# A change to a kernel

A Trainium2 kernel in raw Bass. Each change is traced through the code before it is run; then its result is given, and at the end why.

## The inputs

From the reference program:

~~~python
D_MODEL = 1024
BATCH = 1
SEQ = 512
DEPTH = 1
N_META = 16
N_HEADS = 8
HEAD_DIM = 128
ATTN_WIDTH = N_HEADS * HEAD_DIM
N_IDX_HEADS = 8
IDX_DIM = 64
TOPK_MAX = 256
CONV_WIDTH = D_MODEL
CONV_K = 3
D_FF = ((8 * D_MODEL // 3 + 255) // 256) * 256
Q_BLOCK = 128
EPS = 1e-6
IDX_SCALE = (N_IDX_HEADS ** -0.5) * (IDX_DIM ** -0.5)
_PROJ_SIZES = [ATTN_WIDTH, ATTN_WIDTH, ATTN_WIDTH,
               N_IDX_HEADS * IDX_DIM, IDX_DIM, N_IDX_HEADS,
               CONV_WIDTH, CONV_WIDTH, CONV_WIDTH,
               D_MODEL, D_MODEL]
PROJ_WIDTH = int(sum(_PROJ_SIZES))
PROJ_SPLITS = [int(s) for s in np.cumsum(_PROJ_SIZES)[:-1]]
CHUNK = 64
MIX = D_MODEL
W_LRU = MIX // 2
LRU_BLOCKS = 8
LRU_BW = W_LRU // LRU_BLOCKS
LRU_C = 8.0
CONV_A = 4
SB_HEADS = 4
SB_DH = MIX // 4 // SB_HEADS
SB_W = SB_HEADS * SB_DH
DF_HEADS = 4
DF_DV = MIX // 4 // DF_HEADS
DF_DQK = DF_DV // 2
DF_W = DF_HEADS * DF_DV
D_FF_2 = ((8 * D_MODEL // 3 + 255) // 256) * 256
CONV_FF = 3
def setup_inputs(seed=0):
    out = dict(first_inputs(seed))
    for name, value in second_inputs(seed + 1).items():
        if name != "x":
            out[name + "_2"] = value
    return out
def setup_inputs(seed=0):
    import zlib
    import numpy as np
    out = dict(_drawn_inputs(seed))
    spreads = {}
    factors = {'norm_ffn_g': 3.501,
     'norm1_g_2': 3.212,
     'conv_a_b_2': 8.476,
     'b_rgate_2': 35.903,
     'b_igate_2': 33.338,
     'lam_k1_2': 8.0,
     'subln_g_2': 28.665,
     'norm2_g_2': 11.413,
     'conv_ff_b_2': 23.593,
     'final_g_2': 22.953}
    for name, (base, spread) in spreads.items():
        noise = np.random.default_rng([zlib.crc32(name.encode()), seed]).standard_normal(out[name].shape)
        drawn = base * np.exp(spread * noise) if base else spread * noise
        out[name] = __import__('jax').numpy.asarray(drawn.astype(out[name].dtype))
    for name, factor in factors.items():
        out[name] = (out[name] * factor).astype(out[name].dtype)
    return out
~~~

## The kernel

This version passes the check below. Parts that the changes do not touch are left out, as marked.

~~~python
from contextlib import ExitStack
import numpy as np
import concourse.bass as bass
from concourse import mybir
F32 = mybir.dt.float32
F32R = mybir.dt.float32r
I32 = mybir.dt.int32
ALU = mybir.AluOpType
ACT = mybir.ActivationFunctionType
AX = mybir.AxisListType
P = 128
D = 1024
KC = D // P
T = 512
META = 16
N = T + META
HALF = N // 2
BANK = 512
QB = T // P
HEADS = 8
IDX_HEADS, IDX_DIM = 8, 64
# ... lines 22 to 28 left out
FFC = FF // P
# ... lines 30 to 32 left out
LAM_INIT = 0.8 - 0.6 * float(np.exp(-0.3 * 0))
# ... lines 34 to 45 left out
FIRST, COUNT, OWNER, LETGO = {}, {}, {}, {}
# ... lines 47 to 50 left out
    LETGO[_name] = dict(_n)
# ... lines 52 to 61 left out
DF_UNITS = [(n, b) for n in range(4) for b in range(QB)]
EXT = [META + P * (b + 1) for b in range(QB)]
# ... lines 64 to 67 left out
V_MIX, V_CW, V_FFN, V_FIN, V_N1, V_CAW, V_CAB, V_BR, V_BI, V_LAM, V_N2, V_FIN2, V_ROWS = 0, 8, 32, 40, 48, 56, 72, 76, 80, 84, 88, 96, 104
def two_blocks(nc, x, meta_tokens, norm_mix_g, w_in, w_attn_out, conv_w, w_conv_out, w_out, norm_ffn_g, w_gate,
# ... lines 70 to 72 left out
    with ExitStack() as ctx:
        def sem(name):
            return ctx.enter_context(nc.semaphore(name))
# ... lines 76 to 80 left out
        def place(reg, name, shape, dt=F32):
            nbytes = int(np.prod(shape[1:])) * 4
            t = nc.alloc_sbuf_tensor_at(name, shape, dt, offset=reg[0])
            reg[0] += (nbytes + 31) // 32 * 32
            assert reg[0] <= reg[1], (name, reg)
            return t
        def again(reg, start):
            return [start, reg[1]]
# ... lines 89 to 94 left out
        ident = solo("ident", [P, P])
        ones = solo("ones", [P, P])
        tri = solo("tri", [P, P])
        before = solo("before", [P, P])
        hide = solo("hide", [P, P])
        VEC = solo("VEC", [P, 3, P])
        eps_t = solo("eps_t", [P, 1])
        zero_t = solo("zero_t", [P, 1])
        GF1 = solo("GF1", [P, KC])
# ... lines 104 to 108 left out
        small = solo("small", [P, 128])
        DIST = solo("DIST", [P, T])
        GSUB = solo("GSUB", [P, 64])
        LAMV = solo("LAMV", [P, 4, 32])
        r_a = region(2 * 4 * KC * N)
        a0 = r_a[0]
        AH = place(r_a, "AH", [P, KC, N], F32R)
        AL = place(r_a, "AL", [P, KC, N], F32R)
# ... lines 117 to 129 left out
        XR = place(rb2, "XR", [P, QB, D])
        XM = place(rb2, "XM", [META, D])
        VR = place(rb2, "VR", [P, 3, P])
# ... lines 133 to 141 left out
        QT = place(r_q, "QT", [P, HEADS, T])
# ... lines 143 to 147 left out
        H0 = place(r_x, "H0", [P, KC, N])
# ... lines 149 to 161 left out
        rg2 = again(r_g, g0)
        QI = place(rg2, "QI", [P, 4, T])
        KI = place(rg2, "KI", [P, N])
        WIT = place(rg2, "WIT", [P, N])
        rg3 = again(r_g, g0)
# ... lines 167 to 170 left out
        S = place(r_s, "S", [P, QB, PADS + N])
        rs2 = again(r_s, s0)
        BIAS = place(rs2, "BIAS", [P, T])
        WR = place(rs2, "WR", [P, 2, 4, P])
        R = place(rs2, "R", [P, T])
        r_t = region(4 * (4 * T + QB * 256 + 2 * T + 4 * T))
        t0 = r_t[0]
        SQ = place(r_t, "SQ", [P, 2, N])
# ... lines 179 to 184 stand in the diff
        rt3 = again(r_t, t0)
        LT = place(rt3, "LT", [P, 2, N])
        CT = place(rt3, "CT", [P, 2, T])
        PT = place(rt3, "PT", [P, 2, 5 * P])
        QS = place(rt3, "QS", [P, 2, P])
        YS = place(rt3, "YS", [P, 2, P])
        rt4 = again(r_t, t0)
# ... lines 192 to 194 left out
        rt9 = again(r_t, t0)
# ... lines 196 to 198 left out
        US = place(again(r_t, rt4[0]), "US", [P, 4, T])
        SQT = place(rt4, "SQT", [P, 2, T])
        SS = place(rt4, "SS", [P, T])
        ROOT = place(rt4, "ROOT", [P, T])
        rt5 = again(r_t, t0)
        XC = place(rt5, "XC", [P, 4, T])
        OC = place(rt5, "OC", [P, QB, 256])
        L = place(rt5, "L", [P, 2, 2, T])
        rt6 = again(r_t, rt5[0])
# ... lines 208 to 223 stand in the diff
        h_scratch = nc.dram_tensor("h_scratch", (P, KC, T), F32).ap()
        raw_loaded = [sem(f"raw_loaded{i}") for i in range(RAW_SLOTS)]
        w_hi = sem("w_hi")
        w_ready = sem("w_ready")
        pool_seen = sem("pool_seen")
        dve_seen, act_seen = sem("dve_seen"), sem("act_seen")
        panel_done = sem("panel_done")
# ... lines 231 to 237 stand in the diff
        sq_ready = {n: sem(f"sq_ready_{n}") for n in NORMS}
        ms_added = {n: sem(f"ms_added_{n}") for n in NORMS}
        rt_ready = {n: sem(f"rt_ready_{n}") for n in NORMS}
        rstd_ready = {n: sem(f"rstd_ready_{n}") for n in NORMS}
        normed = {n: sem(f"normed_{n}") for n in NORMS}
        LATE = ["ffn", "n1", "n2", "fin2"]
        ss_added = {n: sem(f"ss_added_{n}") for n in LATE}
# ... lines 245 to 247 left out
        a_hi, a_lo = sem("a_hi"), sem("a_lo")
        b_hi, b_lo = sem("b_hi"), sem("b_lo")
        h_stored, h_loaded = sem("h_stored"), sem("h_loaded")
        ki_ready, ki_twin = sem("ki_ready"), sem("ki_twin")
        wq_done, wq_ready = sem("wq_done"), sem("wq_ready")
        idx_done, relu_done, score_step = sem("idx_done"), sem("relu_done"), sem("score_step")
# ... lines 254 to 261 left out
        small_loaded, wr_cleared = sem("small_loaded"), sem("wr_cleared")
        act_step, dve_step = sem("act_step"), sem("dve_step")
        cl_ready, lam_e, lam_ready, gate_half = sem("cl_ready"), sem("lam_e"), sem("lam_ready"), sem("gate_half")
        lam_sum, cl_exp = sem("lam_sum"), sem("cl_exp")
# ... lines 266 to 277 left out
        block = ctx.enter_context(nc.Block())
        def pick(t, i):
            return t[:, bass.ds(i, 1)].rearrange("p o n -> p (o n)")
        def chunk_of(t, i):
            return t[:, bass.ds(i, 1), 0:T].rearrange("p o n -> p (o n)")
        def cols(ap, w):
            return ap.rearrange("p (a n) -> p a n", a=2) if w == N else ap
        A_USE, B_USE = {}, {}
        for _use, _pieces in ((A_USE, [("mix", KC), ("conv", KC), ("mixed", KC), ("act0", 8), ("act1", 8), ("act2", 6), ("n2", KC)]),
                              (B_USE, [("y", KC), ("ffn", KC), ("n1", KC), ("m2", 7), ("ff0", 8), ("ff1", 8), ("ff2", 6)])):
            _b = 0
            for _n_, _c in _pieces:
                _use[_n_] = _b
                _b += _c
        M2 = {piece: i + 1 for i, piece in enumerate(["lru", "sb0", "sb1", "df0", "df1", "sb2", "sb3"])}
# ... lines 293 to 300 stand in the diff
                k, b = src.shape[0] // P, src.shape[1] // P
                sp.dma_start(RAW[:, slot, 0:k * b].rearrange("p (k b) c -> p k (b c)", b=b),
                             src.rearrange("(k p) c -> p k c", p=P)).then_inc(raw_loaded[slot], 16)
            def run(first, blocks, src):
                with sp.Fori(0, blocks) as i:
                    for j in range(RAW_SLOTS):
                        load((first + j) % RAW_SLOTS, src(i, j), first - RAW_SLOTS + 1 + j + i * RAW_SLOTS)
            def columns(w, c0, width=P):
                return lambda i, j: w[:, bass.ds(i * (4 * width) + (c0 + j * width), width)]
# ... lines 310 to 328 left out
            for name, w in (("co", w_conv_out), ("ao", w_attn_out), ("wo", w_out)):
                run(FIRST[name], 2, columns(w[0], 0))
                if name == "co":
                    sp.wait_ge(h_stored, 16)
                    sp.wait_ge(a_lo, A_USE["conv"] + KC)
                    sp.dma_start(H[:], h_scratch).then_inc(h_loaded, 16)
# ... lines 335 to 351 left out
            for b in range(QB):
                sp.wait_ge(out_ready, b + 1)
                sp.dma_start(out[0, b * P:(b + 1) * P, :], OUT[:, b]).then_inc(stored, 16)
            sp.wait_ge(stored, 16 * QB)
        @block.gpsimd
        def _(pool):
            pool.memset(ident[:], 0.0).then_inc(const_step, 1)
            pool.memset(ones[:], 1.0).then_inc(const_step, 1)
            pool.memset(hide[:], 0.0).then_inc(const_step, 1)
            pool.memset(eps_t[:], EPS).then_inc(const_step, 1)
# ... lines 362 to 372 left out
            def split(slot, w, loaded, used, p):
# ... lines 374 to 379 left out
                nc.gpsimd.tensor_tensor(WL[:, w], RAW[:, slot], WH[:, w].bitcast(F32), ALU.subtract).then_inc(w_ready, 1)
# ... lines 381 to 388 left out
        def _(pe):
            mm = nc.tensor.matmul
            def slot_of(name, i):
                return (FIRST[name] + i) % 2
            def panel(name, i, at, rhs, ready, wide=False, rows=P, kc=KC, half=None, owner=None):
                s = slot_of(name, i)
                rh, rl = rhs
                if half in (None, 0):
                    pe.wait_ge(w_ready, at + (FIRST[name] + 1))
                    who = owner or OWNER[name]
                    if owner is None:
                        pe.wait_ge(freed[who], at + (LETGO[name][who] - 1))
                parts = [(WH, rh), (WH, rl), (WL, rh)]
                last = None
                ks = range(kc) if half is None else range(half * kc // 2, (half + 1) * kc // 2)
                for k in ks:
                    if ready is not None:
                        pe.wait_ge(ready[0], ready[1] + k + 1)
                    for n, (w, a) in enumerate(parts):
                        st, sp_ = k == 0 and n == 0, k == kc - 1 and n == 2
                        if wide:
                            for h in range(2):
                                last = mm(PJ[0:rows, s, h, 0:HALF], w[:, s, k, 0:rows], a[:, k, h * HALF:(h + 1) * HALF], start=st, stop=sp_)
                        else:
                            last = mm(PJ[0:rows, s, 0, 0:T], w[:, s, k, 0:rows], a[:, k, :], start=st, stop=sp_)
                if half in (None, 1):
                    last.then_inc(panel_done, 1)
            def enter(name):
                prev = ORDER[ORDER.index(name) - 1]
                if OWNER[prev] != OWNER[name]:
                    for who in ("act", "dve"):
                        pe.wait_ge(freed[who], LETGO[name][who])
            def stage(name, rhs, ready, lead=None, **kw):
                enter(name)
                first = 0
                if lead:
                    panel(name, 0, 0, rhs, ready, half=0, **kw)
                    lead()
                    panel(name, 0, 0, rhs, ready, half=1, **kw)
                    panel(name, 1, 1, rhs, ready, **kw)
                    first = 1
                with pe.Fori(0, COUNT[name] // 2 - first) as i:
                    for j in range(2):
                        panel(name, j, i * 2 + (2 * first + j), rhs, ready, **kw)
# ... lines 433 to 465 stand in the diff
            pe.wait_ge(freed["act"], LETGO["qi"]["act"])
# ... lines 467 to 488 stand in the diff
                for j in range(2):
                    pe.wait_ge(freed["act"], i * 2 + (LETGO["v"]["act"] + j + 1))
                    pe.wait_ge(v_ready, i * 2 + (j + 1))
                    for t in range(4):
                        nc.tensor.transpose(PX[:, 0, t * P:(t + 1) * P], VTT[:, j, t * P:(t + 1) * P], ident[:])
                    nc.tensor.transpose(PX[0:META, 1, 0:P], VTT[:, j, T:N], ident[:]).then_inc(v_turned, 1)
            stage("cu", a_wide, mix, wide=True)
            stage("cc", a_wide, mix, wide=True)
            enter("gates")
# ... lines 498 to 500 left out
            def qk(i, u):
# ... lines 502 to 505 left out
                last = mm(PX[:, 0, 0:min(EXT[b], BANK)], QS[:, u % 2], head[:, 0:min(EXT[b], BANK)], start=True, stop=True)
# ... lines 507 to 509 left out
            def turn_p(i, u):
# ... lines 511 to 515 left out
                nc.tensor.transpose(TAIL_P[0:META, 0:P], LT[:, u % 2, (b + 1) * P:EXT[b]], ident[:]).then_inc(p_turned, 1)
# ... lines 517 to 524 left out
            def turn_y(i, u):
                pe.wait_ge(ys_ready, i * NU + (u + 2))
                pe.wait_ge(y_ready, i * NU + (u + 1))
                nc.tensor.transpose(TURNED_Y[:, 0:P], YS[:, u % 2], ident[:]).then_inc(y_turned, 1)
# ... lines 529 to 705 left out
            pe.wait_ge(freed["dve"], LETGO["wo2b"]["dve"])
            with pe.Fori(0, COUNT["wo2b"] // 2) as i:
                for j in range(2):
                    slot = slot_of("wo2b", j)
                    pe.wait_ge(freed["dve"], i * 2 + (LETGO["wo2b"]["dve"] - 1 + j))
# ... lines 711 to 716 left out
            for b in range(QB):
                for k in range(KC):
                    pe.wait_ge(normed["fin2"], k + 1)
# ... lines 720 to 724 left out
        def _(act):
# ... lines 726 to 728 left out
            def rows(at, tile, src, n):
                act.dma_start(VR[at:at + n, tile, :], src).then_inc(vec_loaded, 16)
            def flat(v):
                return v.rearrange("o (c p) -> (o c) p", p=P)
            for at, v in ((V_MIX, norm_mix_g), (V_FFN, norm_ffn_g), (V_N1, norm1_g), (V_CAB, conv_a_b), (V_BR, b_rgate),
                          (V_BI, b_igate), (V_LAM, lru_lambda), (V_N2, norm2_g)):
                rows(at, 0, flat(v), v.shape[1] // P)
            for at, v in ((V_FIN, norm_final_g), (V_FIN2, final_g)):
                rows(at, 0, v.rearrange("(c p) -> c p", p=P), KC)
            rows(V_CW, 0, conv_w.rearrange("o j (c p) -> (o j c) p", p=P), 3 * KC)
            rows(V_CAW, 0, conv_a_w.rearrange("o j (c p) -> (o j c) p", p=P), 4 * 4)
            taps = conv_ff_w.rearrange("o j (c p) -> (o j c) p", p=P)
            rows(0, 1, taps[0:4 * FFC], 4 * FFC)
            rows(0, 2, taps[4 * FFC:6 * FFC], 2 * FFC)
            rows(2 * FFC, 2, flat(conv_ff_b), 2 * FFC)
# ... lines 744 to 777 stand in the diff
                act.wait_ge(panel_done, at + (FIRST[name] + 1))
            after("ki", 0)
            go(cols(KI[0:64, :], N), PJ[0:64, 0, :, 0:HALF], ACT.Copy).then_inc(ki_ready, 1)
            go(cols(WIT[64:72, :], N), PJ[64:72, 0, :, 0:HALF], ACT.Copy).then_inc(freed["act"], 1)
            act.wait_ge(ki_ready, 1)
            act.dma_start(KI[64:128, :], KI[0:64, :]).then_inc(ki_twin, 16)
            def copies(name, dst, wide=False):
                with act.Fori(0, COUNT[name] // 2) as i:
                    for j in range(2):
                        s = slot_of(name, j)
                        after(name, i * 2 + j)
                        if wide:
                            go(cols(dst(i * 2 + j), N), PJ[:, s, :, 0:HALF], ACT.Copy).then_inc(freed["act"], 1)
# ... lines 791 to 804 stand in the diff
                    after("v", i * 2 + j)
                    go(cols(VTT[:, j, :], N), PJ[:, slot_of("v", j), :, 0:HALF], ACT.Copy).then_inc(freed["act"], 1)
                for j in range(2):
# ... lines 808 to 813 stand in the diff
            act.wait_ge(h_stored, 16)
            with act.Fori(0, 4) as i:
                def stage_q(u):
                    j, b = units[u]
                    g = i * NU + u
                    if u >= 2:
                        act.wait_ge(qk_done, i * NU + (u - 1))
                    go(QS[:, u % 2], QT[:, bass.ds(i * 2 + j, 1), b * P:(b + 1) * P].rearrange("p o n -> p (o n)"),
                       ACT.Copy, scale=ATT_SCALE).then_inc(qs_ready, 1)
                stage_q(0)
                stage_q(1)
                for s in range(NU + 4):
                    j = s // 2
                    if s % 2 == 1 and j < 6 and j % 3 != 0:
                        act.wait_ge(panel_done, i * 6 + (FIRST["gates"] + j + 1))
                        go(pick(GA if j % 3 == 1 else GB, i * 2 + j // 3), PJ[:, slot_of("gates", j), 0, :],
                           ACT.Tanh, scale=0.5).then_inc(freed["act"], 1)
                    if 0 <= s - 3 < NU:
# ... lines 832 to 834 left out
                        go(QT[:, bass.ds(i * 2 + units[u][0], 1), units[u][1] * P:(units[u][1] + 1) * P].rearrange("p o n -> p (o n)"),
                           TURNED_Y[:, 0:P], ACT.Copy).then_inc(y_ready, 1)
                    if 0 <= s - 1 < NU:
# ... lines 838 to 841 left out
                        go(PT[0:META, u % 2, 4 * P:5 * P], TAIL_P[0:META, 0:P], ACT.Copy).then_inc(pt_ready, 1)
# ... lines 843 to 850 left out
            act.wait_ge(freed["dve"], LETGO["co"]["dve"])
            for k in range(KC):
                go(AH[:, k, 0:T], U[:, k, META:N], ACT.Copy).then_inc(a_hi, 1)
            act.wait_ge(y_ready, 1 + HEADS * QB)
            for k in range(KC):
                go(BH[:, k], QT[:, k], ACT.Copy).then_inc(b_hi, 1)
            act.wait_ge(wr_cleared, 1)
            for g, w in enumerate((w_rgate, w_igate)):
                for r in range(2):
                    act.dma_start(WR[64 * r:64 * r + 64, g, :, 64 * r:64 * r + 64],
                                  w[0].rearrange("(c r) i o -> r i c o", r=2)[r]).then_inc(small_loaded, 16)
            with act.Fori(0, 4) as i:
                for j in range(2):
                    act.wait_ge(mixed_ready, i * 2 + (j + 1))
                    go(AH[:, bass.ds(i * 2 + j, 1), 0:T].rearrange("p o n -> p (o n)"), pick(GB, i * 2 + j), ACT.Copy).then_inc(a_hi, 1)
            def feed(norm_name, stage_name, gain, dst, hi, per=1):
                with act.Fori(0, KC // 2) as i:
                    for j in range(2):
                        c = i * 2 + j
                        if per == 1:
                            act.wait_ge(freed["dve"], c + (LETGO[stage_name]["dve"] + 1))
                        elif j == 0:
                            act.wait_ge(freed["dve"], i + (LETGO[stage_name]["dve"] + 1))
                        if dst is not None:
                            act.sem_inc(act_seen, 1)
                            go(chunk_of(dst, c), pick(H, c), ACT.Identity, bias=zero_t[:], scale=VEC[:, 0, bass.ds(c + gain, 1)]).then_inc(hi, 1)
# ... lines 877 to 911 left out
            def df_step(u):
                if u < len(DF_UNITS):
                    E = (DF_UNITS[u][1] + 1) * P
# ... lines 915 to 923 left out
                if 1 <= u <= len(DF_UNITS):
                    E = (DF_UNITS[u - 1][1] + 1) * P
# ... lines 926 to 963 left out
            def sb_softplus(n):
                act.wait_ge(act_step, 2 * n + 1)
                go(LN[:], LN[:], ACT.Exp, scale=-1.0).then_inc(act_step, 1)
                act.wait_ge(act_step, 2 * n + 2)
                go(LN[:], LN[:], ACT.Ln, bias=ones[:, 0:1]).then_inc(sb_ln, 1)
# ... lines 969 to 975 left out
            go(small[:, 80:96], small[:, 64:80], ACT.Sqrt, bias=eps_t[:], scale=1.0 / 64).then_inc(oc_root, 1)
            sb_z(1)
            sb_softplus(1)
            for n in range(4):
                act.wait_ge(sb_sum, 3 * (n + 1))
                go(Z[:, n % 2], Z[:, n % 2], ACT.Exp).then_inc(sb_w, 1)
                sb_hi(n)
                if n == 1:
                    for c in range(2):
                        act.wait_ge(oc_turned, c + 1)
                        go(BH[:, 6 + c, :], SIDE[c], ACT.Copy).then_inc(b_hi, 1)
# ... lines 987 to 991 left out
            for g, (c0, n) in enumerate(GROUPS):
                name = f"gv{g}"
                with act.Fori(0, n // 2) as i:
                    for j in range(2):
                        q = i * 2 + j
                        for m in range(2):
                            act.wait_ge(freed["dve"], i * 4 + (LETGO[name]["dve"] + 2 * j + m + 1))
                            act.sem_inc(act_seen, 1)
                            go(T1[:, 2 * j + m], US[:, 2 * j + m], ACT.Identity,
                               bias=VEC[:, 2, bass.ds(q + (2 * FFC + FFC * m + c0), 1)],
                               scale=VEC[:, 2, bass.ds(q + (FFC * m + c0), 1)]).then_inc(conv_base, 1)
                            if m == 0:
                                act.wait_ge(taps_done, i * 4 + (2 * c0 + 2 * j + 1))
                                go(SG[:, j], T1[:, 2 * j], ACT.Tanh, scale=0.5).then_inc(tanh_ready, 1)
                        act.wait_ge(ff_step, q + (FFC + c0 + 1))
                        go(pick(BH, q), T2[:, j], ACT.Copy).then_inc(b_hi, 1)
            feed("fin2", "ed2", None, None, None)
            root("fin2")
            for b in range(QB):
                act.wait_ge(out_turned, b + 1)
                go(OUT[:, b], PJ[:, b % 2].rearrange("p a n -> p (a n)"), ACT.Copy).then_inc(out_ready, 1)
        @block.vector
        def _(dve):
            ts, tt, stt = nc.vector.tensor_scalar, nc.vector.tensor_tensor, nc.vector.scalar_tensor_tensor
            for e, credit in ((freed["dve"], CREDIT), (logits_ready, 1), (ys_ready, 1)):
                dve.sem_inc(e, credit)
            steps = [0]
            def step(ins):
                ins.then_inc(dve_step, 1)
                steps[0] += 1
            def settled():
                dve.wait_ge(dve_step, steps[0])
            dve.wait_ge(consts_ready, 5)
# ... lines 1025 to 1088 stand in the diff
                dve.wait_ge(panel_done, at + (FIRST[name] + 1))
            dve.wait_ge(wq_done, 1)
            ts(WQ[:].rearrange("p b h -> p (b h)"), PB6[:, 0:QB * IDX_HEADS], IDX_SCALE, None, ALU.mult).then_inc(wq_ready, 1)
            dve.wait_ge(wq_ready, 1)
            for b in range(QB):
                sc = S[:, b, PADS:PADS + EXT[b]]
                for h in range(IDX_HEADS):
                    n = b * IDX_HEADS + h
                    dve.wait_ge(relu_done, n + 1)
                    if h == 0:
                        ts(sc, RL[:, n % 2, 0:EXT[b]], WQ[:, b, h:h + 1], None, ALU.mult).then_inc(score_step, 1)
                    else:
                        dve.wait_ge(score_step, n)
                        stt(out=sc, in0=RL[:, n % 2, 0:EXT[b]], scalar=WQ[:, b, h:h + 1], in1=sc,
                            op0=ALU.mult, op1=ALU.add).then_inc(score_step, 1)
            dve.wait_ge(score_step, QB * IDX_HEADS)
            for b in range(QB):
                own = S[:, b, PADS + EXT[b] - P:PADS + EXT[b]]
                tt(own, own, hide[:], ALU.add).then_inc(topk_step, 1)
                nc.vector.memset(S[:, b, 0:PADS], SENTINEL).then_inc(topk_step, 1)
            for b in range(QB):
                base = 2 * QB + b * 2 * ROUNDS
                row = S[:, b, 0:PADS + EXT[b]]
# ... lines 1112 to 1116 left out
                    dve.sem_inc(dve_seen, 1)
                    nc.vector.match_replace(row, MX8[:], row, TAKEN).then_inc(topk_step, 1)
            dve.wait_ge(topk_step, 2 * QB * (1 + ROUNDS // 1))
            for b in range(QB):
                m = S[:, b, PADS:PADS + EXT[b]]
                ts(m, m, TAKEN / 1.5, HIDDEN, ALU.is_gt, ALU.mult).then_inc(mask_ready, 1)
            dve.wait_ge(mask_ready, QB)
# ... lines 1124 to 1129 stand in the diff
                    after("cc", i * 2 + j)
                    u = cols(pick(U, i * 2 + j), N)
                    tt(u, u, PJ[:, slot_of("cc", j), :, 0:HALF], ALU.mult).then_inc(freed["dve"], 1)
            dve.wait_ge(mask_ready, 2 * QB)
            dve.wait_ge(freed["dve"], LETGO["gates"]["dve"])
            units = [(j, b) for j in range(2) for b in range(QB)]
            NU = len(units)
            with dve.Fori(0, 4) as i:
                def conv(j):
                    c = i * 2 + j
                    def tap(t):
                        return VEC[:, 0, bass.ds(c + (V_CW + t * KC), 1)]
                    def seen(t):
                        return U[:, bass.ds(c, 1), META - 2 + t:N - 2 + t].rearrange("p o n -> p (o n)")
                    dve.wait_ge(freed["dve"], i * 2 + (LETGO["gates"]["dve"] - 1 + j))
                    ts(CT[:, j], seen(2), tap(2), None, ALU.mult).then_inc(conv_step, 1)
                    for t in (1, 0):
                        dve.wait_ge(conv_step, i * 6 + (3 * j + 2 - t))
                        stt(out=CT[:, j], in0=seen(t), scalar=tap(t), in1=CT[:, j], op0=ALU.mult, op1=ALU.add).then_inc(conv_step, 1)
                for s in range(NU + 2):
                    if s in (1, 7):
# ... lines 1151 to 1153 left out
                        tt(U[:, bass.ds(i * 2 + j, 1), META:N].rearrange("p o n -> p (o n)"), CT[:, j],
                           PJ[:, slot_of("gates", 3 * j), 0, :], ALU.mult).then_inc(freed["dve"], 1)
                    if 0 <= s - 1 < NU:
                        u = s - 1
                        dve.wait_ge(exp_done, i * NU + (u + 1))
                        nc.vector.reciprocal(RINV[:, u % 4:u % 4 + 1], RS[:, u % 2:u % 2 + 1]).then_inc(rinv_ready, 1)
                    if 0 <= s - 2 < NU:
# ... lines 1161 to 1163 left out
                        ts(YS[:, u % 2], PB7[:, 0:P], RINV[:, u % 4:u % 4 + 1], None, ALU.mult).then_inc(ys_ready, 1)
                    if s < NU:
                        b = units[s][1]
                        dve.wait_ge(qk_done, i * NU + (s + 1))
                        tt(LT[:, s % 2, 0:EXT[b]], PX_flat[:, 0:EXT[b]], S[:, b, PADS:PADS + EXT[b]], ALU.add).then_inc(logits_ready, 1)
                        dve.wait_ge(logits_ready, i * NU + (s + 2))
                        nc.vector.tensor_reduce(NMX[:, s % 2:s % 2 + 1], LT[:, s % 2, 0:EXT[b]], AX.X, ALU.max, negate=True).then_inc(max_ready, 1)
                    if s in (0, 5):
                        conv(s // 5)
            for k in range(KC):
                dve.wait_ge(a_hi, A_USE["conv"] + k + 1)
                tt(AL[:, k, 0:T], U[:, k, META:N], AH[:, k, 0:T].bitcast(F32), ALU.subtract).then_inc(a_lo, 1)
            for k in range(KC):
                dve.wait_ge(b_hi, B_USE["y"] + k + 1)
                tt(BL[:, k], QT[:, k], BH[:, k].bitcast(F32), ALU.subtract).then_inc(b_lo, 1)
# ... lines 1179 to 1181 left out
            with dve.Fori(0, 4) as i:
                for j in range(2):
                    after("co", i * 2 + j)
                    g = pick(GB, i * 2 + j)
                    stt(out=g, in0=g, scalar=1.0, in1=PJ[:, slot_of("co", j), 0, :], op0=ALU.add, op1=ALU.mult).then_inc(freed["dve"], 1)
            with dve.Fori(0, 4) as i:
                for j in range(2):
# ... lines 1189 to 1191 left out
                    stt(out=ga, in0=ga, scalar=1.0, in1=PJ[:, slot_of("ao", j), 0, :], op0=ALU.add, op1=ALU.mult).then_inc(freed["dve"], 1)
# ... lines 1193 to 1285 left out
            def df_step(u):
                if u < len(DF_UNITS):
                    n, b = DF_UNITS[u]
                    E = (b + 1) * P
# ... lines 1290 to 1301 left out
                if 1 <= u <= len(DF_UNITS):
                    v = u - 1
                    E = (DF_UNITS[v][1] + 1) * P
# ... lines 1305 to 1485 left out
~~~

## The check

Each version is built for the chip and then run in the instruction-level simulator with its race detector on. The run must end, and the outputs must be finite and agree with the reference within bounds. A version can fail by a data race, a semaphore race, a deadlock, NaN or inf, wrong values, a read of memory that it has not written, or a refusal by the build. The simulator fills memory that was never written with NaN and refuses most reads of bytes that still belong to an earlier tile.

## Change 1, to the kernel above

~~~diff
--- before.py
+++ after.py
@@ -179,6 +179,7 @@
         TN = place(r_t, "TN", [P, 2, N])
         RT = place(r_t, "RT", [P, N])
         RSTD = place(r_t, "RSTD", [P, N])
+        SSM = place(r_t, "SSM", [P, N])
         rt2 = again(r_t, t0)
         RL = place(rt2, "RL", [P, 2, N])
         VTT = place(rt2, "VTT", [P, 2, N])
@@ -208,16 +209,17 @@
         A2 = place(again(r_t, rt5[0]), "A2", [P, 2, T])
         OSQ = place(rt5, "OSQ", [P, QB, 256])
         VT2 = place(rt6, "VT2", [P, 2, T])
-        rt8 = again(r_t, t0)
+        rt8 = again(r_t, t0 + 4 * 10 * T)
         DISTI = place(rt8, "DISTI", [P, T], I32)
         assert top[0] <= nc.sbuf_usable_end, top
         PJ = ctx.enter_context(nc.psum_tensor("PJ", [P, 2, 2, BANK], F32))
         PX = ctx.enter_context(nc.psum_tensor("PX", [P, 2, BANK], F32))
-        PB6 = ctx.enter_context(nc.psum_tensor("PB6", [P, BANK], F32))
-        PB7 = ctx.enter_context(nc.psum_tensor("PB7", [P, BANK], F32))
+        PB = ctx.enter_context(nc.psum_tensor("PB", [P, 2, BANK], F32))
+        PB6, PB7 = PB[:, 0, :], PB[:, 1, :]
+        INDEX_BANKS = [PX[:, :, :].rearrange("p a n -> p (a n)"), PB[:, :, :].rearrange("p a n -> p (a n)")]
         TURNED_Y, TAIL_P = PJ[:, 0, 1, :], PJ[:, 1, 1, :]
-        SB_Z = [PX[:, 0, :], PX[:, 1, :], PB6[:, :]]
-        SB_TAIL = [PB7[:, :], PJ[:, 0, 1, :], PJ[:, 1, 1, :]]
+        SB_Z = [PX[:, 0, :], PX[:, 1, :], PB6]
+        SB_TAIL = [PB7, PJ[:, 0, 1, :], PJ[:, 1, 1, :]]
         SB_OUT = PX[:, 0, :]
         SIDE = [PJ[:, 0, 1, :], PJ[:, 1, 1, :]]
         PX_flat = PX[:, :, :].rearrange("p a n -> p (a n)")
@@ -231,7 +233,8 @@
         freed = {"act": sem("freed_act"), "dve": sem("freed_dve")}
         consts_ready = sem("consts_ready")
         const_step = sem("const_step")
-        x_loaded, meta_loaded, vec_loaded = sem("x_loaded"), sem("meta_loaded"), sem("vec_loaded")
+        x_loaded = [sem(f"x_loaded{h}") for h in range(2)]
+        meta_loaded, vec_loaded, mix_summed = sem("meta_loaded"), sem("vec_loaded"), sem("mix_summed")
         xt_done, h0_ready = sem("xt_done"), sem("h0_ready")
         vec_done, vec_ready = sem("vec_done"), sem("vec_ready")
         NORMS = ["mix", "ffn", "fin", "n1", "n2", "fin2"]
@@ -293,8 +296,11 @@
         M2_PIECES = len(M2)
         @block.sync
         def _(sp):
-            sp.dma_start(XR[:], x[0].rearrange("(t p) d -> p t d", p=P)).then_inc(x_loaded, 16)
             sp.dma_start(XM[:], meta_tokens).then_inc(meta_loaded, 16)
+            for h in range(2):
+                half_d = slice(h * (D // 2), (h + 1) * (D // 2))
+                sp.dma_start(XR[:, :, half_d], x[0].rearrange("(t p) d -> p t d", p=P)[:, :, half_d]).then_inc(x_loaded[h], 16)
+            sp.wait_ge(x_loaded[0], 16)
             def load(slot, src, free):
                 if free is not None:
                     sp.wait_ge(w_ready, free)
@@ -433,33 +439,28 @@
             def late_sum(name):
                 pe.wait_ge(ss_added[name], KC + 2)
                 mm(PX[:, 0, 0:T], ones[:], SS[:], start=True, stop=True).then_inc(ss_summed[name], 1)
-            def norm(name, width):
-                for k in range(KC):
-                    pe.wait_ge(sq_ready[name], k + 1)
-                    if width == N:
-                        mm(PX[:, 0, 0:HALF], ones[:], SQ[:, k % 2, 0:HALF], start=k == 0, stop=k == KC - 1)
-                        last = mm(PX[:, 1, 0:HALF], ones[:], SQ[:, k % 2, HALF:N], start=k == 0, stop=k == KC - 1)
-                    else:
-                        last = mm(PX[:, 0, 0:T], ones[:], SQ[:, k % 2, 0:T], start=k == 0, stop=k == KC - 1)
-                    last.then_inc(ms_added[name], 1)
             a_wide = (AH[:, :, :], AL[:, :, :])
             a_x = (AH[:, :, META:N], AL[:, :, META:N])
             a_t = (AH[:, :, 0:T], AL[:, :, 0:T])
             b_t = (BH[:, :, :], BL[:, :, :])
             pe.wait_ge(consts_ready, 5)
-            pe.wait_ge(vec_loaded, 16 * 15)
-            for t, rows in enumerate((V_ROWS, 88, 88)):
-                last = nc.tensor.transpose(PB6[:, t * P:t * P + rows], VR[0:rows, t, :], ident[0:rows, 0:rows])
-            last.then_inc(vec_done, 1)
-            pe.wait_ge(x_loaded, 16)
             pe.wait_ge(meta_loaded, 16)
             for k in range(KC):
+                if k % (KC // 2) == 0:
+                    pe.wait_ge(x_loaded[k // (KC // 2)], 16)
                 if k >= 2:
                     pe.wait_ge(h0_ready, k - 1)
                 for t in range(QB):
                     nc.tensor.transpose(PJ[:, k % 2, 0, t * P:(t + 1) * P], XR[:, t, k * P:(k + 1) * P], ident[:])
                 nc.tensor.transpose(PJ[:, k % 2, 1, 0:META], XM[:, k * P:(k + 1) * P], ident[0:META, 0:META]).then_inc(xt_done, 1)
-            norm("mix", N)
+            pe.wait_ge(vec_loaded, 16 * 15)
+            for t, rows in enumerate((V_ROWS, 88, 88)):
+                last = nc.tensor.transpose(PB6[:, t * P:t * P + rows], VR[0:rows, t, :], ident[0:rows, 0:rows])
+            last.then_inc(vec_done, 1)
+            pe.wait_ge(ms_added["mix"], KC)
+            for h in range(2):
+                last = mm(PX[:, h, 0:HALF], ones[:], SSM[:, h * HALF:(h + 1) * HALF], start=True, stop=True)
+            last.then_inc(mix_summed, 1)
             mix = (a_lo, A_USE["mix"])
             panel("ki", 0, 0, a_wide, mix, wide=True, rows=IDX_DIM + IDX_HEADS)
             stage("qi", a_x, mix)
@@ -467,22 +468,29 @@
             for b in range(QB):
                 last = nc.tensor.transpose(PB6[:, b * 8:b * 8 + 8], WIT[64:72, META + b * P:META + (b + 1) * P], ident[64:72, 64:72])
             last.then_inc(wq_done, 1)
-            pe.wait_ge(freed["act"], LETGO["q"]["act"])
-            pe.wait_ge(ki_twin, 16)
-            for b in range(QB):
-                for h in range(IDX_HEADS):
-                    n, r = b * IDX_HEADS + h, 64 * (h % 2)
-                    if n >= 2:
-                        pe.wait_ge(relu_done, n - 1)
-                    dst = (PX_flat, PJ[:, 0].rearrange("p a n -> p (a n)"))[n % 2]
-                    lhs = QI[r:r + 64, h // 2, b * P:(b + 1) * P]
-                    last = mm(dst[:, 0:min(EXT[b], BANK)], lhs, KI[r:r + 64, 0:min(EXT[b], BANK)], start=True, stop=True)
-                    if EXT[b] > BANK:
-                        last = mm(dst[:, BANK:EXT[b]], lhs, KI[r:r + 64, BANK:EXT[b]], start=True, stop=True)
-                    last.then_inc(idx_done, 1)
+            def index_product(n):
+                b, h = n // IDX_HEADS, n % IDX_HEADS
+                r = 64 * (h % 2)
+                if n >= 2:
+                    pe.wait_ge(relu_done, n - 1)
+                dst = INDEX_BANKS[n % 2]
+                lhs = QI[r:r + 64, h // 2, b * P:(b + 1) * P]
+                last = mm(dst[:, 0:min(EXT[b], BANK)], lhs, KI[r:r + 64, 0:min(EXT[b], BANK)], start=True, stop=True)
+                if EXT[b] > BANK:
+                    last = mm(dst[:, BANK:EXT[b]], lhs, KI[r:r + 64, BANK:EXT[b]], start=True, stop=True)
+                last.then_inc(idx_done, 1)
+            enter("q")
+            per_half = QB * IDX_HEADS // (2 * COUNT["q"])
+            for h in range(2 * COUNT["q"]):
+                panel("q", h // 2, h // 2, a_x, mix, half=h % 2)
+                if h == 0:
+                    pe.wait_ge(freed["act"], LETGO["q"]["act"])
+                    pe.wait_ge(ki_twin, 16)
+                    pe.wait_ge(wq_ready, 1)
+                for n in range(h * per_half, (h + 1) * per_half):
+                    index_product(n)
+            stage("k", a_wide, mix, wide=True)
             pe.wait_ge(relu_done, QB * IDX_HEADS)
-            stage("q", a_x, mix)
-            stage("k", a_wide, mix, wide=True)
             with pe.Fori(0, 4) as i:
                 for j in range(2):
                     panel("v", j, i * 2 + j, a_wide, mix, wide=True)
@@ -744,34 +752,28 @@
             act.dma_start(GSUB[:], subln_g[0].partition_broadcast(P)).then_inc(small_loaded, 16)
             for n, v in enumerate((lam_q1, lam_k1, lam_q2, lam_k2)):
                 act.dma_start(LAMV[:, n, :], v[0].partition_broadcast(P)).then_inc(small_loaded, 16)
+            def square(k):
+                act.wait_ge(h0_ready, k + 1)
+                if k >= 2:
+                    act.wait_ge(ms_added["mix"], k - 1)
+                go(SQ[:, k % 2], H0[:, k], ACT.Square).then_inc(sq_ready["mix"], 1)
+            for k in range(KC):
+                act.wait_ge(xt_done, k + 1)
+                go(H0[:, k, META:N], PJ[:, k % 2, 0, :], ACT.Copy)
+                go(H0[:, k, 0:META], PJ[:, k % 2, 1, 0:META], ACT.Copy).then_inc(h0_ready, 1)
+                if k >= 1:
+                    square(k - 1)
+            square(KC - 1)
+            act.dma_start(h_scratch, H0[:, :, META:N]).then_inc(h_stored, 16)
             act.wait_ge(vec_done, 1)
             for t, n in enumerate((V_ROWS, 4 * FFC, 4 * FFC)):
                 last = go(VEC[:, t, 0:n], PB6[:, t * P:t * P + n], ACT.Copy)
             last.then_inc(vec_ready, 1)
-            act.wait_ge(cl_ready, 1)
-            go(small[:, 4:8], small[:, 0:4], ACT.Exp, scale=-1.0).then_inc(cl_exp, 1)
-            act.wait_ge(lam_sum, 1)
-            go(small[:, 42:44], small[:, 40:42], ACT.Exp).then_inc(lam_e, 1)
+            act.wait_ge(mix_summed, 1)
+            go(cols(RT[:], N), PX[:, :, 0:HALF], ACT.Sqrt, bias=eps_t[:], scale=1.0 / D).then_inc(rt_ready["mix"], 1)
             for k in range(KC):
-                act.wait_ge(xt_done, k + 1)
-                go(H0[:, k, META:N], PJ[:, k % 2, 0, :], ACT.Copy)
-                go(H0[:, k, 0:META], PJ[:, k % 2, 1, 0:META], ACT.Copy).then_inc(h0_ready, 1)
-            act.wait_ge(h0_ready, KC)
-            act.dma_start(h_scratch, H0[:, :, META:N]).then_inc(h_stored, 16)
-            def norm(name, src, width, src_ready, split, per=1):
-                for k in range(KC):
-                    act.wait_ge(src_ready[0], src_ready[1] + k // per + 1)
-                    if k >= 2:
-                        act.wait_ge(ms_added[name], k - 1)
-                    go(SQ[:, k % 2, 0:width], src[:, k, :], ACT.Square).then_inc(sq_ready[name], 1)
-                act.wait_ge(ms_added[name], KC)
-                ms = PX[:, :, 0:HALF] if width == N else PX[:, 0, 0:T]
-                go(cols(RT[:, 0:width], width), ms, ACT.Sqrt, bias=eps_t[:], scale=1.0 / D).then_inc(rt_ready[name], 1)
-                if split:
-                    for k in range(KC):
-                        act.wait_ge(normed[name], k + 1)
-                        go(AH[:, k, 0:width], TN[:, k % 2, 0:width], ACT.Copy).then_inc(a_hi, 1)
-            norm("mix", H0, N, (h0_ready, 0), True)
+                act.wait_ge(normed["mix"], k + 1)
+                go(AH[:, k], TN[:, k % 2], ACT.Copy).then_inc(a_hi, 1)
             def slot_of(name, i):
                 return (FIRST[name] + i) % 2
             def after(name, at):
@@ -791,14 +793,17 @@
                         else:
                             go(dst(i * 2 + j), PJ[:, s, 0, :], ACT.Copy).then_inc(freed["act"], 1)
             copies("qi", lambda c: pick(QI, c))
-            for n in range(QB * IDX_HEADS):
-                b = n // IDX_HEADS
-                act.wait_ge(idx_done, n + 1)
-                if n >= 2:
-                    act.wait_ge(score_step, n - 1)
-                src = (PX_flat, PJ[:, 0].rearrange("p a n -> p (a n)"))[n % 2]
-                go(RL[:, n % 2, 0:EXT[b]], src[:, 0:EXT[b]], ACT.Relu).then_inc(relu_done, 1)
-            copies("q", lambda c: pick(QT, c))
+            per_half = QB * IDX_HEADS // (2 * COUNT["q"])
+            for h in range(2 * COUNT["q"]):
+                for n in range(h * per_half, (h + 1) * per_half):
+                    E = EXT[n // IDX_HEADS]
+                    act.wait_ge(idx_done, n + 1)
+                    if n >= 2:
+                        act.wait_ge(score_step, n - 1)
+                    go(RL[:, n % 2, 0:E], INDEX_BANKS[n % 2][:, 0:E], ACT.Relu).then_inc(relu_done, 1)
+                if h % 2 == 1:
+                    after("q", h // 2)
+                    go(QT[:, h // 2], PJ[:, slot_of("q", h // 2), 0, :], ACT.Copy).then_inc(freed["act"], 1)
             copies("k", lambda c: pick(KT, c), wide=True)
             with act.Fori(0, 4) as i:
                 for j in range(2):
@@ -808,6 +813,10 @@
                     act.wait_ge(v_turned, i * 2 + (j + 1))
                     go(V[:, 0:4, bass.ds((i * 2 + j) * P, P)], PX[:, 0, :].rearrange("p (t d) -> p t d", t=4), ACT.Copy)
                     go(V[0:META, 4, bass.ds((i * 2 + j) * P, P)], PX[0:META, 1, 0:P], ACT.Copy).then_inc(v_ready, 1)
+            act.wait_ge(cl_ready, 1)
+            go(small[:, 4:8], small[:, 0:4], ACT.Exp, scale=-1.0).then_inc(cl_exp, 1)
+            act.wait_ge(lam_sum, 1)
+            go(small[:, 42:44], small[:, 40:42], ACT.Exp).then_inc(lam_e, 1)
             copies("cu", lambda c: pick(U, c), wide=True)
             units = [(j, b) for j in range(2) for b in range(QB)]
             NU = len(units)
@@ -1025,64 +1034,26 @@
             step(nc.vector.tensor_copy(DIST[:], DISTI[:]))
             settled()
             step(stt(out=DIST[:], in0=DIST[:], scalar=-1.0, in1=DIST[:], op0=ALU.mult, op1=ALU.max))
+            for k in range(KC):
+                dve.wait_ge(sq_ready["mix"], k + 1)
+                if k == 0:
+                    nc.vector.tensor_copy(SSM[:], SQ[:, 0]).then_inc(ms_added["mix"], 1)
+                else:
+                    dve.wait_ge(ms_added["mix"], k)
+                    tt(SSM[:], SSM[:], SQ[:, k % 2], ALU.add).then_inc(ms_added["mix"], 1)
             dve.wait_ge(vec_ready, 1)
-            step(tt(GF1[:], VEC[:, 0, V_FIN:V_FIN + KC], VEC[:, 0, V_N1:V_N1 + KC], ALU.mult))
-            lam = VEC[:, 0, V_LAM:V_LAM + 4]
-            stt(out=small[:, 0:4], in0=lam, scalar=-1.0, in1=lam, op0=ALU.mult, op1=ALU.max).then_inc(cl_ready, 1)
-            dve.wait_ge(small_loaded, 16 * 5)
-            step(tt(LAMV[:, 0, :], LAMV[:, 0, :], LAMV[:, 1, :], ALU.mult))
-            step(tt(LAMV[:, 2, :], LAMV[:, 2, :], LAMV[:, 3, :], ALU.mult))
-            settled()
-            nc.vector.tensor_reduce(small[:, 40:42], LAMV[:, 0:4:2, :], AX.X, ALU.add).then_inc(lam_sum, 1)
-            dve.wait_ge(cl_exp, 1)
-            e, z, z2, q = small[:, 4:8], small[:, 8:12], small[:, 12:16], small[:, 28:32]
-            z = small[:, 32:36]
-            z2 = small[:, 36:40]
-            q = small[:, 8:12]
-            step(ts(q, e, 2.0, None, ALU.add))
-            settled()
-            step(nc.vector.reciprocal(z, q))
-            settled()
-            step(tt(z, z, e, ALU.mult))
-            settled()
-            step(tt(z2, z, z, ALU.mult))
-            settled()
-            step(ts(q, z2, 1.0 / 15, None, ALU.mult))
-            for m in (13, 11, 9, 7, 5, 3):
-                settled()
-                step(stt(out=q, in0=q, scalar=1.0 / m, in1=z2, op0=ALU.add, op1=ALU.mult))
-            settled()
-            step(stt(out=q, in0=q, scalar=1.0, in1=z, op0=ALU.add, op1=ALU.mult))
-            step(ts(small[:, 12:16], lam, -1.0, 0.0, ALU.mult, ALU.max))
-            settled()
-            step(stt(out=q, in0=q, scalar=2.0, in1=small[:, 12:16], op0=ALU.mult, op1=ALU.add))
-            settled()
-            step(ts(small[:, 16:20], q, -4.0, None, ALU.mult))
-            step(ts(small[:, 20:24], q, 4.0, None, ALU.mult))
-            step(ts(small[:, 24:28], VEC[:, 0, V_BR:V_BR + 4], 0.5, None, ALU.mult))
-            step(ts(small[:, 28:32], VEC[:, 0, V_BI:V_BI + 4], 0.5, None, ALU.mult))
-            step(ts(GSUB[:], GSUB[:], 1.0 - LAM_INIT, None, ALU.mult))
-            dve.wait_ge(lam_e, 1)
-            step(tt(small[:, 44:45], small[:, 43:44], small[:, 42:43], ALU.subtract))
-            settled()
-            step(ts(small[:, 44:45], small[:, 44:45], LAM_INIT, None, ALU.subtract))
-            settled()
-            def norm(name, src, gain, width, split):
-                dve.wait_ge(rt_ready[name], 1)
-                nc.vector.reciprocal(RSTD[:, 0:width], RT[:, 0:width]).then_inc(rstd_ready[name], 1)
-                dve.wait_ge(rstd_ready[name], 1)
-                for k in range(KC + 1):
-                    if k < KC:
-                        dst = TN[:, k % 2, 0:width] if split else src[:, k, :]
-                        if split and k >= 2:
-                            dve.wait_ge(a_lo, A_USE[name] + k - 1)
-                        stt(out=dst, in0=src[:, k, :], scalar=VEC[:, 0, gain + k:gain + k + 1], in1=RSTD[:, 0:width],
-                            op0=ALU.mult, op1=ALU.mult).then_inc(normed[name], 1)
-                    if k >= 1 and split:
-                        dve.wait_ge(a_hi, A_USE[name] + k)
-                        tt(AL[:, k - 1, 0:width], TN[:, (k - 1) % 2, 0:width], AH[:, k - 1, 0:width].bitcast(F32),
-                           ALU.subtract).then_inc(a_lo, 1)
-            norm("mix", H0, V_MIX, N, True)
+            dve.wait_ge(rt_ready["mix"], 1)
+            nc.vector.reciprocal(RSTD[:], RT[:]).then_inc(rstd_ready["mix"], 1)
+            dve.wait_ge(rstd_ready["mix"], 1)
+            for k in range(KC + 1):
+                if k < KC:
+                    if k >= 2:
+                        dve.wait_ge(a_lo, A_USE["mix"] + k - 1)
+                    stt(out=TN[:, k % 2], in0=H0[:, k], scalar=VEC[:, 0, V_MIX + k:V_MIX + k + 1], in1=RSTD[:],
+                        op0=ALU.mult, op1=ALU.mult).then_inc(normed["mix"], 1)
+                if k >= 1:
+                    dve.wait_ge(a_hi, A_USE["mix"] + k)
+                    tt(AL[:, k - 1], TN[:, (k - 1) % 2], AH[:, k - 1].bitcast(F32), ALU.subtract).then_inc(a_lo, 1)
             def slot_of(name, i):
                 return (FIRST[name] + i) % 2
             def after(name, at):
@@ -1124,6 +1095,48 @@
             for b in range(QB):
                 own = S[:, b, PADS + EXT[b] - P:PADS + EXT[b]]
                 tt(own, own, hide[:], ALU.min).then_inc(mask_ready, 1)
+            dve.wait_ge(vec_ready, 1)
+            step(tt(GF1[:], VEC[:, 0, V_FIN:V_FIN + KC], VEC[:, 0, V_N1:V_N1 + KC], ALU.mult))
+            lam = VEC[:, 0, V_LAM:V_LAM + 4]
+            stt(out=small[:, 0:4], in0=lam, scalar=-1.0, in1=lam, op0=ALU.mult, op1=ALU.max).then_inc(cl_ready, 1)
+            dve.wait_ge(small_loaded, 16 * 5)
+            step(tt(LAMV[:, 0, :], LAMV[:, 0, :], LAMV[:, 1, :], ALU.mult))
+            step(tt(LAMV[:, 2, :], LAMV[:, 2, :], LAMV[:, 3, :], ALU.mult))
+            settled()
+            nc.vector.tensor_reduce(small[:, 40:42], LAMV[:, 0:4:2, :], AX.X, ALU.add).then_inc(lam_sum, 1)
+            dve.wait_ge(cl_exp, 1)
+            e, z, z2, q = small[:, 4:8], small[:, 8:12], small[:, 12:16], small[:, 28:32]
+            z = small[:, 32:36]
+            z2 = small[:, 36:40]
+            q = small[:, 8:12]
+            step(ts(q, e, 2.0, None, ALU.add))
+            settled()
+            step(nc.vector.reciprocal(z, q))
+            settled()
+            step(tt(z, z, e, ALU.mult))
+            settled()
+            step(tt(z2, z, z, ALU.mult))
+            settled()
+            step(ts(q, z2, 1.0 / 15, None, ALU.mult))
+            for m in (13, 11, 9, 7, 5, 3):
+                settled()
+                step(stt(out=q, in0=q, scalar=1.0 / m, in1=z2, op0=ALU.add, op1=ALU.mult))
+            settled()
+            step(stt(out=q, in0=q, scalar=1.0, in1=z, op0=ALU.add, op1=ALU.mult))
+            step(ts(small[:, 12:16], lam, -1.0, 0.0, ALU.mult, ALU.max))
+            settled()
+            step(stt(out=q, in0=q, scalar=2.0, in1=small[:, 12:16], op0=ALU.mult, op1=ALU.add))
+            settled()
+            step(ts(small[:, 16:20], q, -4.0, None, ALU.mult))
+            step(ts(small[:, 20:24], q, 4.0, None, ALU.mult))
+            step(ts(small[:, 24:28], VEC[:, 0, V_BR:V_BR + 4], 0.5, None, ALU.mult))
+            step(ts(small[:, 28:32], VEC[:, 0, V_BI:V_BI + 4], 0.5, None, ALU.mult))
+            step(ts(GSUB[:], GSUB[:], 1.0 - LAM_INIT, None, ALU.mult))
+            dve.wait_ge(lam_e, 1)
+            step(tt(small[:, 44:45], small[:, 43:44], small[:, 42:43], ALU.subtract))
+            settled()
+            step(ts(small[:, 44:45], small[:, 44:45], LAM_INIT, None, ALU.subtract))
+            settled()
             dve.wait_ge(freed["act"], LETGO["cc"]["act"])
             with dve.Fori(0, 4) as i:
                 for j in range(2):
~~~

### Trace

1. Hunks in order.
 - SSM [P, N] is added after RSTD in `r_t`.
 - DISTI moves to `t0 + 4 * 10 * T`; PB6 and PB7 become the two banks of one tensor PB; INDEX_BANKS is PX and PB.
 - `x_loaded` becomes two semaphores; `mix_summed` is new.
 - SP: XM loads first, then XR in two column halves.
 - PE: `norm` goes; x transposes precede the VEC transposes; one ones-product over SSM replaces eight; index products interleave with half panels of "q".
 - ACT: squares interleave with the H0 copies; the small Exp pair moves after the v copies; relus interleave with the QT copies, reading INDEX_BANKS.
 - DVE: accumulates squares into SSM; the GF1/lambda block moves after the mask.

2. Space in `r_t`: 4 * (2048 + 1024 + 1024 + 2048) = 24576 bytes. SQ takes 0 to 4224, TN to 8448, RT to 10560, RSTD to 12672, SSM to 14784. DISTI takes 20480 to 22528. Could ACT's early squares overwrite DISTI, since nothing now orders `tensor_copy(DIST[:], DISTI[:])` before them? SQ ends at 4224, so the move removes that overlap, and SSM is clear of it too.

3. The first later tiles over SSM: QS lies at 13440 to 14464, PT at 8320 to 13440, YS from 14464. The last reader of SSM is PE's product, which raises `mix_summed`; ACT waits for it before the Sqrt and only later writes PT and QS. DVE's YS write comes after `rt_ready`, which follows `mix_summed`. RL lies over SQ: SQ's last reader is DVE's eighth add, whose `ms_added` 8 PE awaits before the index products that let ACT write RL. Closed.

4. PSUM: PJ takes 4 banks, PX 2, PB 2, in total 8. Each PB half is 2 KiB, so `dst[:, 0:min(EXT[b], BANK)]` and `dst[:, BANK:EXT[b]]` each stay in one bank; EXT is 144, 272, 400, 528. PB6 and PB7 are now views, and the printed uses only slice them or list them, which a view allows.

5. Loading and transposes. PE waits `meta_loaded` 16, then `x_loaded[0]` at k=0 and `x_loaded[1]` at k=4. Chunks 0 to 3 read columns 0 to 511, exactly half 0; 4 to 7 read half 1. Each semaphore has one DMA, so 16 means all landed, as the Trainium skill's DMA page requires. SP's additional `wait_ge(x_loaded[0], 16)` depends on its own DMA only.

6. The start-up ring of PE, ACT and DVE. PE transposes k into PJ[k%2] after `h0_ready` k-1 for k>=2. ACT at k copies twice, raises `h0_ready` to k+1, then squares k-1.
 Square 0 has no SQ wait. Square 2 waits `ms_added` 1, which DVE raises after reading SQ[0]; square 7 waits 6, raised by the add of chunk 5, the earlier holder of slot 1. DVE's k-th add waits `sq_ready` k+1 and its own `ms_added` k, so the read of SSM is fenced.
 Is DVE stuck on something later in ACT? Before this loop it waits only for Pool's constants among printed lines; `vec_ready` now comes after the loop. No cycle.

7. `act.dma_start(h_scratch, H0...)` lost its explicit `wait_ge(h0_ready, KC)`. Can the DMA read an unfinished H0? `square(KC - 1)` contains `act.wait_ge(h0_ready, k + 1)` with value 8, issued before the DMA on the same sequencer. The wait is still there.

8. VEC: 8 + 2 + 1 + 1 + 3 = 15 row loads, matching `16 * 15`. PE transposes into PB6, ACT waits `vec_done`, copies, raises `vec_ready`. PE's next write of PB6 is the wq transposes, after `freed["act"]` from qi copies that follow those VEC copies on ACT. No bank overlap.

9. Sum: `mm(PX[:, h, 0:HALF], ones[:], SSM...)` contracts 128 partitions of fp32, 264 columns, start and stop both true. SSM holds the sum over all eight chunks, so the value equals the old accumulated mean square up to rounding. ACT reads both PX halves after `mix_summed`, raised by the second matmul, and matmuls complete in program order by the Trainium skill's TensorE page. RSTD, TN, AH and AL use the old counts: a_lo k-1 frees TN slot k%2, and each subtraction awaits a_hi k.

10. Index interleave. QT has 8 panels, so 16 halves and `per_half` = 32 / 16 = 2. `panel` with half=0 does k 0 to 3, half=1 does 4 to 7 and raises `panel_done`; start is only at k=0, so accumulation stays open across index products. Those go to PX and PB, never PJ, and their start flags clear other banks only.
 h=0: half panel, `freed["act"]` for all qi copies, `ki_twin`, `wq_ready`, products 0 and 1. Product 1 overwrites PB6, where wq was; DVE's read of it raises `wq_ready`, now awaited. DVE gets there once `wq_done` is up, which PE raised before. Closed.

11. Middle and last trips. Product 2 waits `relu_done` 1 and rewrites PX; product 31 waits 30 and rewrites PB. ACT's relu n waits `score_step` n-1, so DVE has finished RL slot n%2. ACT copies QT[0] after relus 2 and 3; PE's panel 2 at h=4 waits freed at LETGO+1, one q copy, whose products 2 and 3 PE issued at h=1. At h=15 the relus 30, 31 precede copy 7. Both orders agree, so no cycle.
 QT is written while QI, KI, RL and S are live; printed places put them in r_q, r_g, r_t and r_s. Whether something else occupies r_q then is in lines left out.

12. After "k", PE waits `relu_done` 32 before v transposes reuse PX. PB7's later user comes after the same wait. `enter("k")` needs nothing as the copies of both are ACT's.

13. Moved lambda block. DVE raises `cl_ready` and `lam_sum`, then waits `cl_exp`; ACT, after v copies, waits `cl_ready`, then `lam_sum`. The v stage needs nothing from DVE's lambda block. ACT's cu copies follow `lam_e`; DVE's wait for LETGO["cc"]["act"] follows the block. No cycle. `small_loaded` 80 is met by GSUB and four LAMV loads; the WR loads come later on ACT, beyond attention that needs DVE. `settled()` counts steps in trace order, so it stays consistent, and fences DIST too.

14. Removed names: the three `norm` helpers and the scalar `x_loaded`. The printed later norms use `late_sum`, `feed` and `root`. Any other caller would sit in lines left out, and none is printed.

15. Weighing: no printed line fails. The riskiest new access is product 1's write over wq's bank, closed by `pe.wait_ge(wq_ready, 1)`; next is early SQ against DISTI, closed by the new offset. The forecast is a pass.

Verdict before the run: it passes the check (chance of passing: 88 in 100).

### Result

The version passed the check.

## Why change 1 passed

A near version failed with a data race:

~~~text
RaceCondition: Single-core race (core 0)
WRITE(SQ_106) without proper synchronization with prior op READ(DISTI_134) which is DVE instruction #1, but this WRITE is only synchronized with DVE instructions through #0.
Prior Instruction I-7052 : DVE TensorCopy wait:S[consts_ready]>=5 out=[dt.float32@DIST_67_set:[[512, 128], [1, 512]]] in=[dt.int32@DISTI_134_set:[[512, 128], [1, 512]]]  update:S[dve_step]++1
Current Instruction I-5565 : ACT Activation wait:S[h0_ready]>=1 out=[dt.float32@SQ_106_set:[[1056, 128], [1, 528]]] in=[dt.float32@H0_90_set:[[4224, 128], [1, 528]], 0, 1, 0] func=ActivationFunctionType.Square  update:S[sq_ready_mix]++1
~~~

From that version to this one:

~~~diff
--- before.py
+++ after.py
@@ -210,5 +210,5 @@
         OSQ = place(rt5, "OSQ", [P, QB, 256])
         VT2 = place(rt6, "VT2", [P, 2, T])
-        rt8 = again(r_t, t0)
+        rt8 = again(r_t, t0 + 4 * 10 * T)
         DISTI = place(rt8, "DISTI", [P, T], I32)
         assert top[0] <= nc.sbuf_usable_end, top
~~~

The riskiest place is ACT's first `square(0)`, which writes SQ slot 0 at the start of `r_t`, while DVE still has to read DISTI with `nc.vector.tensor_copy(DIST[:], DISTI[:])`.

Before the change ACT ran `act.wait_ge(cl_ready, 1)` ahead of its squares. DVE raised `cl_ready` after the DISTI copy had been awaited by `settled()`, so that wait also protected DISTI. The change moves it behind the v copies. The squares now wait for `h0_ready` and, from k = 2, `ms_added`. Square 0 has no DVE wait at all.

The near version kept `rt8 = again(r_t, t0)`. DISTI then takes bytes 0 to 2048 of the region and SQ slot 0 bytes 0 to 2112. Its message names exactly that pair: ACT's Square writing SQ, with `h0_ready` as its wait, against DVE's read of DISTI.

The passing version places DISTI at `t0 + 4 * 10 * T`, bytes 20480 to 22528 of 24576. SQ, TN, RT, RSTD and SSM end at 14784, so no order is needed between them. The deciding rule, from the message, is that a write over bytes another engine reads must be ordered after that read; the code here removes the overlap instead.

On a chip. No chip run of this version is shown, and a pass in the simulator leaves that open.

The trace in hindsight. Step 2 decided it: it saw the lost order and recounted the offsets correctly.

Step 3 says "DVE's eighth add"; chunk 0 is a `tensor_copy`, so there are seven adds, and the eighth `ms_added` comes from the seventh.

Step 6 says DVE "waits only for Pool's constants"; it also runs `settled()` on its own `dve_step`, which adds no cycle.

Step 8 credits "qi copies"; read as step 10 reads `LETGO["q"]`, `LETGO["qi"]` counts releases before qi, ending with the WIT copy. That copy also follows the VEC copies. The table's definition is left out.

Step 10 takes `COUNT["q"]` from QT's shape. The pass settles, for the simulator, steps 11 and 14's doubts about left-out lines.

To carry over. When a change moves a semaphore wait later on one engine, list every tile whose reuse that wait also ordered, and check that each one either no longer shares bytes or has another wait.
